# A change to a kernel

A Trainium2 kernel in raw Bass for eight cores. Each change is traced through the code before it is run; then its result is given, and at the end why.

## The inputs

From the reference program:

~~~python
D_MODEL = 1024
BATCH = 4
SEQ = 4096
DEPTH = 1
MEM_LEN = 256
FOX_HEAD_DIM = 64
FOX_WIDTH = D_MODEL // 2
FOX_HEADS = FOX_WIDTH // FOX_HEAD_DIM
HGRN_KDIM = 128
HGRN_VDIM = 128
HGRN_WIDTH = D_MODEL - FOX_WIDTH
HGRN_HEADS = HGRN_WIDTH // HGRN_VDIM
IN_COLS = 3 * FOX_WIDTH + FOX_HEADS + 4 * HGRN_WIDTH
XATTN_HEADS = 4
XATTN_HEAD_DIM = D_MODEL // XATTN_HEADS
D_FF = 2816
CONV_WIDTH = 3
Q_BLOCK = 128
HGRN_CHUNK = 64
LN_EPS = 1e-5
RMS_EPS = 1e-6
ALPHA = (2.0 * DEPTH) ** 0.25
BETA = (8.0 * DEPTH) ** -0.25
def setup_inputs(seed: int = 0) -> dict:
    key = jax.random.key(seed)
    ks = jax.random.split(key, 24)
    f32 = jnp.float32
    nrm = lambda k, shp, s: jax.random.normal(k, shp, f32) * s
    d_is = D_MODEL ** -0.5
    col_scale = jnp.concatenate([
        jnp.ones((2 * FOX_WIDTH,), f32), jnp.full((FOX_WIDTH,), BETA, f32),
        jnp.ones((FOX_HEADS + 2 * HGRN_WIDTH,), f32), jnp.full((HGRN_WIDTH,), BETA, f32),
        jnp.ones((HGRN_WIDTH,), f32)])
    kv_scale = jnp.concatenate([jnp.ones((D_MODEL,), f32), jnp.full((D_MODEL,), BETA, f32)])
    return {
        'x': nrm(ks[0], (BATCH, SEQ, D_MODEL), 1.0),
        'mem': nrm(ks[1], (BATCH, MEM_LEN, D_MODEL), 1.0),
        'w_in': nrm(ks[2], (DEPTH, D_MODEL, IN_COLS), d_is) * col_scale,
        'b_fox_f': jax.random.uniform(ks[3], (DEPTH, FOX_HEADS), f32, 1.0, 4.0),
        'hgrn_lb_logits': nrm(ks[4], (DEPTH + 1, HGRN_WIDTH), 0.5),
        'hgrn_norm_g': 1.0 + nrm(ks[5], (DEPTH, HGRN_WIDTH), 0.02),
        'w_out': nrm(ks[6], (DEPTH, D_MODEL, D_MODEL), d_is * BETA),
        'ln1_g': 1.0 + nrm(ks[7], (DEPTH, D_MODEL), 0.02),
        'ln1_b': nrm(ks[8], (DEPTH, D_MODEL), 0.02),
        'xa_wq': nrm(ks[9], (DEPTH, D_MODEL, D_MODEL), d_is),
        'xa_wkv': nrm(ks[10], (DEPTH, D_MODEL, 2 * D_MODEL), d_is) * kv_scale,
        'xa_wo': nrm(ks[11], (DEPTH, D_MODEL, D_MODEL), d_is * BETA),
        'ln2_g': 1.0 + nrm(ks[12], (DEPTH, D_MODEL), 0.02),
        'ln2_b': nrm(ks[13], (DEPTH, D_MODEL), 0.02),
        'ffn_w_up': nrm(ks[14], (DEPTH, D_MODEL, 2 * D_FF), d_is),
        'ffn_conv_w': nrm(ks[15], (DEPTH, CONV_WIDTH, 2 * D_FF), CONV_WIDTH ** -0.5),
        'ffn_conv_b': nrm(ks[16], (DEPTH, 2 * D_FF), 0.02),
        'ffn_w_down': nrm(ks[17], (DEPTH, D_FF, D_MODEL), D_FF ** -0.5 * BETA),
        'ln3_g': 1.0 + nrm(ks[18], (DEPTH, D_MODEL), 0.02),
        'ln3_b': nrm(ks[19], (DEPTH, D_MODEL), 0.02),
    }
~~~

## The kernel

This version passes the check below. Parts that the changes do not touch are left out, as marked.

~~~python
from contextlib import ExitStack
import numpy as np
import concourse.bass as bass
import concourse.mybir as mybir
from concourse.bass_utils import run_bass_kernel_spmd
F32 = mybir.dt.float32
BF16 = mybir.dt.bfloat16
AF = mybir.ActivationFunctionType
ALU = mybir.AluOpType
D = 1024
NCH = 8
TCTX = 4096
# ... lines 13 to 31 left out
C_N = 386
# ... lines 33 to 49 left out
        before = self.left.get(i)
# ... lines 51 to 69 left out
def build_program():
    nc = bass.Bass("TRN2", target_bir_lowering=False)
    dt_in = lambda n, sh: nc.dram_tensor(n, sh, F32, kind="ExternalInput").ap()
# ... lines 73 to 81 left out
    winB = dt_in("winB", [4, 128, NCH * 512])
# ... lines 83 to 86 left out
    cst_d = dt_in("cst", [128, C_N])
# ... lines 88 to 90 left out
    with ExitStack() as es:
        uid = [0]
        def T(n, sh, dt, stack=es):
            uid[0] += 1
            return stack.enter_context(nc.sbuf_tensor("sb%d_%s" % (uid[0], n), sh, dt))
        spare = {"engine": [], "pool": [], "sp": []}
        def signals(names, of="engine"):
            out = []
            for n in names.split():
# ... lines 100 to 104 left out
                out.append(Signal(sem, 1 if of == "engine" else 16, start, of))
            return out
        def stage(sigs, rings, pe, act, dve, pool, sp):
            run(nc, sigs, rings, pe, act, dve, pool, sp)
            for s in sigs:
                spare[s.of].append((s.sem, s.n))
# ... lines 111 to 113 left out
        cst = T("cst", [128, C_N], BF16)
        ones_v = T("ones_v", [128, 128], BF16)
        ones_1 = T("ones_1", [128, 128], BF16)
        lbt = T("lbt", [128, 16], F32)
        nbf = T("nbf", [128, 1], F32)
        ident = cst[:, C_ID:C_ID + 128]
        Ah = T("Ah", [128, NCH, 8], BF16)
        A = T("A", [128, NCH, TP], BF16)
# ... lines 122 to 125 left out
        def mix():
            with ExitStack() as es_m:
# ... lines 128 to 130 left out
                M = lambda n, sh, dt: T(n, sh, dt, es_m)
# ... lines 132 to 139 left out
                WB = [M("WB%d" % i, [128, NCH, 512], BF16) for i in range(2)]
# ... lines 141 to 159 left out
                vt = [M("vt%d" % i, [128, 8, 128], BF16) for i in range(2)]
# ... lines 161 to 166 left out
                kd = M("kd", [128, 1024], BF16)
                ktl = M("ktl", [128, 576], BF16)
                qr = M("qr", [128, 512], F32)
                qt = M("qt", [128, 514], BF16)
                qe = M("qe", [128, 514], BF16)
# ... lines 172 to 177 left out
                Sbf = M("Sbf", [128, 10, 128], BF16)
                stb = M("stb", [128, 512], BF16)
                sth = M("sth", [128, 2], BF16)
# ... lines 181 to 183 left out
                qh, gh, oh, lh = [M(n, [128, 4, 8], F32) for n in ("qh", "gh", "oh", "lh")]
                ohq = M("ohq", [128, 4, 8], BF16)
                assert nc.sbuf_base <= TOP - 5 * SLOT, nc.sbuf_base - TOP + 5 * SLOT
                sg = signals("lbexp misc init gate_ps gate_exp gate_log cums split t_ps ckd bkd wqd proj_ps proj s_ps p_exp pv scaled "
                             "rcp normed ot_ps ot_sb mh_d hs_ps sh_d ph_exp hv_ps hnorm ht_ps h_sb f_ps zed sig kfac cumd ends tails "
                             "tail_e kdec mids e_neg e_mid e_cum q_ps q_sb qtd ktld g_ps g_sb lgd kt_ps kdT_sb sc_ps scd st_ps "
                             "state state_b hsd ho_ps o_ps o_sb o_sq ss_ps ssl comb eu gained mixed hfin hfin_a hp_ps hp_sb")
                (lbexp, misc, init, gate_ps, gate_exp, gate_log, cums, split, t_ps, ckd, bkd, wqd, proj_ps, proj, s_ps, p_exp, pv, scaled,
                 rcp, normed, ot_ps, ot_sb, mh_d, hs_ps, sh_d, ph_exp, hv_ps, hnorm, ht_ps, h_sb, f_ps, zed, sig, kfac, cumd, ends, tails,
                 tail_e, kdec, mids, e_neg, e_mid, e_cum, q_ps, q_sb, qtd, ktld, g_ps, g_sb, lgd, kt_ps, kdT_sb, sc_ps, scd, st_ps, state,
                 state_b, hsd, ho_ps, o_ps, o_sb, o_sq, ss_ps, ssl, comb, eu, gained, mixed, hfin, hfin_a, hp_ps, hp_sb) = sg
                sp_s = signals("pp_in hmask_in", "sp")
                pp_in, hmask_in = sp_s
                po_s = signals("cst_in x_in0 x_in1 xh_in wa_in0 wa_in1 wb_in0 wb_in1 wff_in sel_in w_out_in", "pool")
                cst_in, x_in, xh_in, wa_in, wb_in, wff_in, sel_in, w_out_in = (po_s[0], po_s[1:3], po_s[3], po_s[4:6], po_s[6:8], po_s[8],
                                                                               po_s[9], po_s[10])
                sring, ring = Ring([0, 1, 2, 3]), Ring([])
                def flat(t):
                    return t[:].rearrange("p c n -> p (c n)")
                def chunks(t):
                    return t.rearrange("p (c s) -> p c s", s=64)
                def n_steps(n):
                    return 8 * (n % 4) + 8
                STEPS = [(n, s) for n in range(16) for s in range(n_steps(n))]
                FIRST = {n: t for t, (n, s) in reversed(list(enumerate(STEPS)))}
                def step(n, s):
                    j = n % 4
                    return s, max(0, 128 * (s - 8 * j - 4)), s >= 8 * j + 4
                plan, bank_of, busy = {}, {}, {6: [], 7: []}
                def do(t, *phase):
# ... lines 214 to 246 stand in the diff
                            do(t + 3, "split", ph[1])
                            if ph[1] % 2:
                                do(t + 4, "own", ph[1])
                        elif ph == ("turn", b):
                            do(t + 2, "wq", j)
                        elif ph == ("f", n, 0):
                            f0_at = t
                        elif ph == ("f", n, 1):
# ... lines 255 to 260 stand in the diff
                            else:
                                do(t + 1, "load_w")
                            if j == 0 and p < 3:
                                do(t + 14, "load_p", p + 1)
# ... lines 265 to 332 stand in the diff
                left = {}
                def take(e, phase, drained, *event):
                    b = bank_of[phase]
                    before = left.get(b)
                    left[b] = (drained, event)
                    if before:
                        e.wait_ge(*before[0].past(*before[1]))
                    return ps[b]
                def go(e, phases, t):
                    for ph in plan.get(t, ()):
                        if ph[0] in phases:
                            phases[ph[0]](e, *ph[1:])
# ... lines 345 to 347 left out
                def pool_load(e, n, k):
                    e.wait_ge(*(g_ps.past(n - 1) if k else f_ps.past(n - 1, 0)))
                    e.dma_start(out=flat(xb[k]), in_=xP[2 * (n % 4) + k]).then_inc(*x_in[k](n))
                def pool_load_p(e, p):
                    if p >= 2:
                        e.wait_ge(*proj_ps.past("vi", 4 * (p - 2) + 3, 1, 1))
                        e.wait_ge(*g_ps.past(4 * (p - 2) + 3))
                    e.dma_start(out=flat(WA[p % 2]), in_=winA[p]).then_inc(*wa_in[p % 2](p))
                    e.dma_start(out=flat(WB[p % 2]), in_=winB[p]).then_inc(*wb_in[p % 2](p))
                def pool_load_w(e):
                    e.wait_ge(*g_ps.past(15))
                    e.dma_start(out=flat(W), in_=w_outP).then_inc(*w_out_in())
# ... lines 360 to 378 left out
                def pool_keys_decayed(e, n):
                    if n:
                        e.wait_ge(*kt_ps.past(n - 1))
                    e.wait_ge(*tail_e.past(n))
                    e.wait_ge(*kfac.past(n))
                    e.tensor_tensor(out=kd[:], in0=R1[:], in1=R2[:], op=ALU.mult).then_inc(*kdec(n))
                def pool_states(e, n, k):
                    a, b = ((1, 5), (5, 9), (9, 10))[k]
                    e.wait_ge(*state.past(n, (3, 7, 8)[k]))
                    if k == 0 and n:
                        e.wait_ge(*o_ps.past(n - 1))
                        e.wait_ge(*ho_ps.past(n - 1))
                    e.tensor_copy(out=Sbf[:, a:b, :], in_=Sal[:, a:b, :]).then_inc(*state_b(n, k))
                def pool_mixed(e, n):
                    p, j = n // 4, n % 4
                    e.wait_ge(*gained.past(n))
                    e.tensor_tensor(out=A[:, 4 + p, SEG * j + 2:SEG * j + SEG], in0=osb[:], in1=gf[n % 2][:],
                                    op=ALU.mult).then_inc(*mixed(n))
                def pool(e):
# ... lines 398 to 406 stand in the diff
                        e.memset(V1[i][:, :, :, 64:65], 1.0).then_inc(*init(i))
                    phases = {"load": pool_load, "load_p": pool_load_p, "load_w": pool_load_w, "mh": pool_mh, "kf": pool_keys,
                              "kd": pool_keys_decayed, "sb": pool_states, "mixed": pool_mixed}
                    for t in TICKS:
                        go(e, phases, t)
                    e.wait_ge(*w_out_in.past())
                def pe_scores(e, t):
                    n, s = STEPS[t]
                    p, j = n // 4, n % 4
                    kt, off, diag = step(n, s)
                    if s == 0:
                        e.wait_ge(*proj.past("q", n))
# ... lines 419 to 437 left out
                    if diag:
                        for x in range(2):
                            h = 2 * p + x
                            e.matmul(ps[i[x]][:, 0:512 - off], sel[:, 128 * h:128 * h + 128], F2[j][:, off:512], start=False, stop=False)
                            e.matmul(ps[i[x]][:, 0:128], ident, cst[:, C_TRI:C_TRI + 128], start=False, stop=True).then_inc(*s_ps(t, x))
                def pe_values(e, t):
# ... lines 444 to 451 left out
                    if s >= 8 * j:
                        e.wait_ge(*proj.past("vi", n, (s - 8 * j) // 4, s % 4 // 2))
# ... lines 454 to 462 left out
                def pe_gate(e, b):
                    pt = take(e, ("gate", b), gate_exp, b)
# ... lines 465 to 470 left out
                def pe_decays_turned(e, b):
                    take(e, ("turn", b), ckd, *(("q", b) if b % 2 == 0 else (b,)))
                    pt = pb[bank_of["turn", b]]
                    if b == 0:
                        e.wait_ge(*cst_in.past())
# ... lines 476 to 483 left out
                def pe_key(e, n, k):
                    p = n // 4
                    pt = take(e, ("k", n, k), proj, "k", n, k)
# ... lines 487 to 492 left out
                def pe_value(e, n, k, half):
                    p = n // 4
                    pt = take(e, ("vi", n, k, half), proj, "vi", n, k, half)
# ... lines 496 to 499 left out
                    mm.then_inc(*proj_ps("vi", n, k, half))
                def pe_forget(e, n, k):
                    p = n // 4
                    pt = take(e, ("f", n, k), zed, n, k)
                    if n % 4 == 0 and k == 0:
                        e.wait_ge(*wb_in[p % 2].past(p))
                    for c in range(NCH):
                        mm = e.matmul(pt[:, :], WB[p % 2][:, c, 0:128], xb[k][:, c, :], start=(c == 0), stop=(c == NCH - 1))
                    mm.then_inc(*f_ps(n, k))
                def pe_query(e, n):
                    p = n // 4
                    pt = take(e, ("q", n), proj, "q", n)
                    for c in range(NCH):
                        mm = e.matmul(pt[:, :], WB[p % 2][:, c, 128:256], xb[1][:, c, :], start=(c == 0), stop=(c == NCH - 1))
                    mm.then_inc(*proj_ps("q", n))
                def pe_query_r(e, n):
                    p = n // 4
                    pt = take(e, ("qr", n), q_sb, n)
                    for c in range(NCH):
                        mm = e.matmul(pt[:, :], WB[p % 2][:, c, 256:384], xb[1][:, c, :], start=(c == 0), stop=(c == NCH - 1))
                    mm.then_inc(*q_ps(n))
                def pe_out_gate(e, n):
                    p = n // 4
                    pt = take(e, ("g", n), g_sb, n)
                    for c in range(NCH):
                        mm = e.matmul(pt[:, :], WB[p % 2][:, c, 384:512], xb[1][:, c, :], start=(c == 0), stop=(c == NCH - 1))
                    mm.then_inc(*g_ps(n))
                def pe_halo_projections(e, p):
                    pt = take(e, ("hp", p), hp_sb, p)
                    if p == 0:
                        e.wait_ge(*xh_in.past())
                    for k in range(3):
                        for c in range(NCH):
                            mm = e.matmul(pt[:, 8 * k:8 * k + 8], WB[p % 2][:, c, 128 + 128 * k:256 + 128 * k], xh[:, c, :], start=(c == 0),
                                          stop=(c == NCH - 1))
                    mm.then_inc(*hp_ps(p))
                def pe_out_turned(e, n):
                    take(e, ("ot", n), ot_sb, n)
                    pt = pb[bank_of["ot", n]]
# ... lines 539 to 542 left out
                def pe_halo_scores(e, p):
                    take(e, ("hs", p), sh_d, p)
# ... lines 545 to 549 left out
                def pe_halo_head(e, p, x):
                    pt = bank("hs", p)
# ... lines 552 to 555 left out
                def pe_halo_values(e, p):
                    pt = take(e, ("hv", p), hnorm, "o", p)
# ... lines 558 to 563 left out
                def pe_halo_turned(e, p):
                    take(e, ("ht", p), h_sb, p)
                    e.wait_ge(*hnorm.past("o", p))
                    e.transpose(pb[bank_of["ht", p]][:, 0:8], Onh[:], ident[0:8, 0:8]).then_inc(*ht_ps(p))
                def pe_keys_turned(e, n):
                    take(e, ("T", n), kdT_sb, n)
                    pt = pb[bank_of["T", n]]
                    e.wait_ge(*kdec.past(n))
                    for t in range(8):
                        mm = e.transpose(pt[:, 128 * t:128 * t + 128], kd[:, 128 * t:128 * t + 128], ident)
                    mm.then_inc(*kt_ps(n))
                def pe_chunk_scores(e, n):
                    pt = take(e, ("sc", n), scd, n)
                    e.wait_ge(*ktld.past(n))
                    e.wait_ge(*qtd.past("t", n))
                    for t in range(4):
                        mm = e.matmul(pt[:, 128 * t:128 * t + 128], ktl[:, 64 + 128 * t:192 + 128 * t], qt[:, 2 + 128 * t:130 + 128 * t])
                    mm.then_inc(*sc_ps(n))
                def pe_sum(e, n, s):
                    p = n // 4
                    pt = bank("st", n, s // 4)[:, 128 * (s % 4):128 * (s % 4) + 128]
                    v = vt[n % 2]
                    if s == 0:
                        for t in range(4):
                            r = slice(0, 128 if t < 3 else 64)
                            mm = e.matmul(pt, kdT[r, t, :], v[r, t, :], start=(t == 0), stop=(t == 3))
                    else:
                        c = 6 + s
                        r = slice(64 * (c % 2), 64 * (c % 2) + 64)
# ... lines 593 to 599 stand in the diff
                        mm = pe_sum(e, n, s)
                    if k == 2:
                        e.wait_ge(*qtd.past("t", n))
                        mm = e.matmul(bank("st", n, 2)[64:128, 256:258], ktl[:, 0:64], qt[:, 0:2])
                    mm.then_inc(*st_ps("e", n, k))
                def pe_sums_odd(e, n, k):
                    e.wait_ge(*st_ps.past("e", n, k))
                    for s in ((1, 3), (5, 7), (9,))[k]:
# ... lines 608 to 619 stand in the diff
                    e.wait_ge(*state_b.past(n, 2))
                    for m in range(8):
                        t = m // 2
                        if m % 2 == 0:
                            e.matmul(pt[:, 128 * t:128 * t + 128], vt[n % 2][:, 4 + t, :], stb[:, 128 * t:128 * t + 128], start=True,
                                     stop=False, skip_group_check=True)
                        mm = e.matmul(pt[:, 64 * m:64 * m + 64], Sbf[:, 2 + m, :], qe[:, 2 + 64 * m:66 + 64 * m], start=False,
                                      stop=True, skip_group_check=True)
                    mm.then_inc(*o_ps(n))
                def pe_squares(e, n):
                    pt = take(e, ("ss", n), ssl, n)
                    e.wait_ge(*o_sq.past(n))
                    e.matmul(pt[:, :], ones_v[:], osq[:]).then_inc(*ss_ps(n))
                def pe_final(e):
                    e.wait_ge(*hfin.past("q"))
                    e.matmul(ps[0][:, 0:32], ones_v[:], ohq[:].rearrange("p h q -> p (h q)")).then_inc(*ss_ps("h"))
                def pe(e):
                    left.clear()
                    phases = {"gate": pe_gate, "turn": pe_decays_turned, "k": pe_key, "vi": pe_value, "f": pe_forget, "q": pe_query,
                              "qr": pe_query_r, "g": pe_out_gate, "hp": pe_halo_projections, "ot": pe_out_turned, "hs": pe_halo_scores,
                              "hs_o": pe_halo_scores_odd, "hv": pe_halo_values, "ht": pe_halo_turned, "T": pe_keys_turned,
                              "sc": pe_chunk_scores, "st": pe_sums, "st_o": pe_sums_odd, "ho": pe_halo_out, "o": pe_out,
                              "ss": pe_squares, "fin": pe_final}
# ... lines 643 to 648 left out
                def act_exps(e, t):
# ... lines 650 to 654 left out
                    for x in range(2):
# ... lines 656 to 659 left out
                        e.activation(out=PT[no % NPT][:, 0:512 - off], in_=ps[sring.of.get((t, x), 0)][:, 0:512 - off], func=AF.Exp,
                                     scale=0.125, bias=Bk[j][:, kt, 2 * p + x:2 * p + x + 1]).then_inc(*p_exp(t, x))
                def act_gate(e, b):
# ... lines 663 to 667 left out
                    e.activation(out=spt[:], in_=bank("gate", b)[0:96, :], func=AF.Exp, bias=nbf[0:96, 0:1],
# ... lines 669 to 689 left out
                def act_ends(e, n):
                    e.wait_ge(*cumd.past(n))
                    if n >= 2:
                        e.wait_ge(*state.past(n - 2, 9))
                    e.activation(out=el[n % 2][:], in_=chunks(R3[:])[:, 6:16, 63], func=AF.Exp).then_inc(*ends(n))
                def act_tail(e, n):
                    e.wait_ge(*tails.past("e", n))
                    e.activation(out=R2[:], in_=R2[:], func=AF.Exp).then_inc(*tail_e(n))
                def act_neg(e, n):
                    e.wait_ge(*mids.past(n))
                    if n:
                        e.wait_ge(*ktld.past(n - 1))
                    e.activation(out=En[:], in_=R4[:], func=AF.Exp, scale=-1.0).then_inc(*e_neg(n))
# ... lines 703 to 707 left out
                def act_out_gate(e, n):
                    e.wait_ge(*g_sb.past(n))
                    if n >= 2:
                        e.wait_ge(*comb.past(n - 2))
# ... lines 712 to 714 left out
                def act_keys_turned(e, n):
# ... lines 716 to 718 left out
                    e.activation(out=kdT[:].rearrange("p t n -> p (t n)"), in_=pb[bank_of["T", n]][:, :], func=AF.Copy).then_inc(*kdT_sb(n))
# ... lines 720 to 724 left out
                def act_scale(e, n):
# ... lines 726 to 728 left out
                    e.activation(out=lm[:], in_=bank("ss", n)[:, :], func=AF.Ln, bias=RMS_EPS).then_inc(*ssl(n))
                def act_scaled(e, n):
                    e.wait_ge(*comb.past(n))
                    e.activation(out=lm[:], in_=lm[:], func=AF.Exp).then_inc(*eu(n))
# ... lines 733 to 737 left out
                def act_final(e):
# ... lines 739 to 744 left out
                    e.wait_ge(*comb.past("h"))
                    e.activation(out=qh[:], in_=qh[:], func=AF.Exp).then_inc(*eu("h"))
# ... lines 747 to 794 left out
                def dve_decays_turned(e, b):
# ... lines 796 to 812 left out
                    else:
# ... lines 814 to 817 left out
                        e.tensor_tensor(out=Bk[j][:], in0=ck[:, 0:n, :], in1=cqh[:, b:b + 1, :].broadcast_to([128, n, 8]),
                                        op=ALU.subtract).then_inc(*bkd("all", j))
                        e.wait_ge(*bkd.past("all", j))
                        e.tensor_scalar(out=Bk[j][:, 0:4, :], in0=Bk[j][:, 0:4, :], scalar1=pp[:, PP_MASK:PP_MASK + 1], scalar2=None,
                                        op0=ALU.add).then_inc(*bkd(j))
                def dve_key(e, n, k):
# ... lines 824 to 829 left out
                    e.tensor_copy(out=KT[p % 2][:, 512 * b:512 * b + 512], in_=bank("k", n, k)[:, :]).then_inc(*proj("k", n, k))
                def dve_value(e, n, k, half):
# ... lines 832 to 835 left out
                    if n >= 2 and k == 0 and half == 0:
                        e.wait_ge(*o_ps.past(n - 2))
                        e.wait_ge(*ho_ps.past(n - 2))
                    e.wait_ge(*proj_ps.past("vi", n, k, half))
# ... lines 840 to 843 left out
                    e.tensor_copy(out=vt[n % 2][:, t:t + 2, :], in_=src[:, :, 1, :]).then_inc(*proj("vi", n, k, half))
                def dve_query(e, n):
# ... lines 846 to 848 left out
                    e.tensor_copy(out=QT[n % 2][:], in_=bank("q", n)[:, :]).then_inc(*proj("q", n))
                def dve_forget(e, n, k):
# ... lines 851 to 854 left out
                    e.tensor_scalar(out=R1[:, 512 * k:512 * k + 512], in0=bank("f", n, k)[:, :], scalar1=-80.0, scalar2=None,
                                    op0=ALU.max).then_inc(*zed(n, k))
                def dve_query_r(e, n):
# ... lines 858 to 860 left out
                    e.tensor_copy(out=qr[:], in_=bank("qr", n)[:, :]).then_inc(*q_sb(n))
                def dve_out_gate(e, n):
                    e.wait_ge(*g_ps.past(n))
                    if n >= 2:
                        e.wait_ge(*mixed.past(n - 2))
                    e.tensor_scalar(out=gf[n % 2][:], in0=bank("g", n)[:, :], scalar1=-80.0, scalar2=None, op0=ALU.max).then_inc(*g_sb(n))
                def dve_halo_projections(e, p):
                    pt = bank("hp", p)
# ... lines 869 to 881 left out
                def dve_tails(e, n):
                    e.wait_ge(*cumd.past(n))
                    e.tensor_tensor(out=R2[:, 0:448], in0=R3[:, 447:448].broadcast_to([128, 448]), in1=R3[:, 0:448],
                                    op=ALU.subtract).then_inc(*tails("r", n))
                    ce = chunks(R3[:, 448:1024])
                    e.tensor_tensor(out=chunks(R2[:, 448:1024]), in0=ce[:, :, 63:64].broadcast_to([128, 9, 64]), in1=ce,
                                    op=ALU.subtract).then_inc(*tails("e", n))
                def dve_mids(e, n):
# ... lines 890 to 892 left out
                    e.tensor_tensor(out=chunks(R4[:]), in0=ce, in1=ce[:, :, 31:32].broadcast_to([128, 9, 64]),
                                    op=ALU.subtract).then_inc(*mids(n))
                def dve_ktl(e, n):
# ... lines 896 to 898 left out
                    e.wait_ge(*e_neg.past(n))
                    e.wait_ge(*kfac.past(n))
                    e.tensor_tensor(out=ktl[:], in0=R1[:, 448:1024], in1=En[:], op=ALU.mult).then_inc(*ktld(n))
                def dve_qt(e, n):
# ... lines 903 to 909 left out
                    e.tensor_tensor(out=qt[:, 0:2], in0=qh[:, p, 2 * j:2 * j + 2], in1=Ea[:, 0:2], op=ALU.mult)
                    e.tensor_tensor(out=qt[:, 2:514], in0=qr[:], in1=Ea[:, 2:514], op=ALU.mult).then_inc(*qtd("t", n))
                def dve_qe(e, n):
                    p, j = n // 4, n % 4
                    e.wait_ge(*e_cum.past(n))
                    if n:
                        e.wait_ge(*o_ps.past(n - 1))
                        e.wait_ge(*ho_ps.past(n - 1))
                    e.tensor_tensor(out=qe[:, 0:2], in0=qh[:, p, 2 * j:2 * j + 2], in1=Ec[:, 0:2], op=ALU.mult)
                    e.tensor_tensor(out=qe[:, 2:514], in0=qr[:], in1=Ec[:, 2:514], op=ALU.mult).then_inc(*qtd("e", n))
                def dve_chunk_scores(e, n):
# ... lines 921 to 923 left out
                    e.tensor_tensor(out=stb[:].rearrange("p (t n) -> p t n", n=128),
                                    in0=bank("sc", n)[:, :].rearrange("p (t n) -> p t n", n=128),
                                    in1=cst[:, C_HM:C_HM + 128].unsqueeze(1).broadcast_to([128, 4, 128]), op=ALU.mult).then_inc(*scd(n))
                def dve_states(e, n, k):
                    if k == 0:
                        e.wait_ge(*ends.past(n))
# ... lines 930 to 932 left out
                    for s in ((0, 1, 2, 3), (4, 5, 6, 7), (8, 9))[k]:
                        sums = bank("st", n, k)[:, 128 * (s % 4):128 * (s % 4) + 128]
                        dst = S0[:] if s == 9 else Sal[:, s + 1, :]
                        if s:
                            e.wait_ge(*state.past(n, s - 1))
                        elif n % 4:
                            e.wait_ge(*state.past(n - 1, 9))
                        else:
                            e.tensor_copy(out=dst, in_=sums).then_inc(*state(n, 0))
                            continue
                        e.scalar_tensor_tensor(out=dst, in0=Sal[:, s, :] if s else S0[:], scalar=el[n % 2][:, s:s + 1], in1=sums,
                                               op0=ALU.mult, op1=ALU.add).then_inc(*state(n, s))
                    if k == 2:
                        if n:
                            e.wait_ge(*ho_ps.past(n - 1))
                        e.tensor_tensor(out=sth[64:128, :], in0=bank("st", n, 2)[64:128, 256:258], in1=cst[64:128, C_HH:C_HH + 2],
                                        op=ALU.mult).then_inc(*hsd(n))
# ... lines 950 to 956 stand in the diff
                        e.wait_ge(*mixed.past(n - 1))
                    e.tensor_copy(out=osb[:], in_=bank("o", n)[:, :]).then_inc(*o_sb(n))
                def dve_combine(e, n):
                    e.wait_ge(*ssl.past(n))
                    e.wait_ge(*lgd.past(n))
                    e.scalar_tensor_tensor(out=lm[:], in0=lm[:], scalar=-0.5, in1=lg[n % 2][:], op0=ALU.mult,
                                           op1=ALU.subtract).then_inc(*comb(n))
                def dve_gain(e, n):
                    h = n // 4
                    e.wait_ge(*eu.past(n))
                    e.wait_ge(*o_sq.past(n))
# ... lines 968 to 992 left out
                def dve_out_turned(e, n):
                    p, j = n // 4, n % 4
                    e.wait_ge(*ot_ps.past(n))
                    e.tensor_copy(out=A[:, p, SEG * j + 2:SEG * j + SEG], in_=pb[bank_of["ot", n]][:, 0:512]).then_inc(*ot_sb(n))
                def dve_halo_scores(e, p):
                    e.wait_ge(*mh_d.past(p, 1))
                    e.wait_ge(*hs_ps.past(p, 1))
                    e.scalar_tensor_tensor(out=Mh[:], in0=bank("hs", p)[:, 0:448].rearrange("p (x k q) -> p x k q", x=2, q=8), scalar=0.125,
                                           in1=Mh[:], op0=ALU.mult, op1=ALU.add).then_inc(*sh_d(p))
                def dve_halo_norm(e, p):
                    o = bank("hv", p)[0:8, 0:130].rearrange("p (x n) -> p x n", x=2)
# ... lines 1004 to 1013 left out
                def dve_halo_turned(e, p):
                    e.wait_ge(*ht_ps.past(p))
                    e.tensor_copy(out=Ah[:, p, :], in_=pb[bank_of["ht", p]][:, 0:8]).then_inc(*h_sb(p))
                def dve_final(e):
                    e.wait_ge(*hfin.past("o", 15))
                    e.tensor_tensor(out=ohq[:], in0=oh[:], in1=oh[:], op=ALU.mult).then_inc(*hfin("q"))
                    e.wait_ge(*hfin_a.past("l"))
                    e.wait_ge(*hfin_a.past("lg"))
                    e.scalar_tensor_tensor(out=qh[:], in0=qh[:], scalar=-0.5, in1=lh[:], op0=ALU.mult, op1=ALU.subtract).then_inc(*comb("h"))
                    e.tensor_tensor(out=oh[:], in0=oh[:], in1=gh[:], op=ALU.mult).then_inc(*hfin("g"))
                    e.wait_ge(*eu.past("h"))
                    e.wait_ge(*hfin.past("g"))
                    for h in range(4):
                        d = e.scalar_tensor_tensor(out=Ah[:, 4 + h, :], in0=oh[:, h, :], scalar=pp[:, PP_NG + h:PP_NG + h + 1],
                                                   in1=qh[:, h, :], op0=ALU.mult, op1=ALU.mult)
                    d.then_inc(*hfin("A"))
                def dve(e):
# ... lines 1031 to 1040 left out
                    e.tensor_tensor(out=lbt[:, 4:8], in0=lbt[:, 8:12], in1=lbt[:, 12:16], op=ALU.add).then_inc(*misc("sum"))
                    e.wait_ge(*misc.past("sum"))
# ... lines 1043 to 1050 left out
                    phases = {"scan": dve_cumulate, "split": dve_gate_split, "own": dve_own, "turn_d": dve_decays_turned, "k_d": dve_key,
                              "vi_d": dve_value, "q_d": dve_query, "f_d": dve_forget, "qr_d": dve_query_r, "g_d": dve_out_gate,
                              "hp_d": dve_halo_projections, "sum": dve_sum, "tails": dve_tails, "mids": dve_mids, "ktl": dve_ktl,
# ... lines 1054 to 1065 left out
        def post(A, W):
# ... lines 1067 to 1104 left out
            st = [at("st%d" % i, [128, 8], F32, o_w + 18432 + 32 * i) for i in range(2)]
# ... lines 1106 to 1486 left out
            def dve_q(e, h):
                for dc, b in q_order:
# ... lines 1489 to 1492 left out
                    e.tensor_copy(out=QX[:, dc, c0:c0 + w], in_=ps[ring.of.get(("q", h, dc, b), 0)][:, 0:w]).then_inc(*q_sb(h, dc, b))
# ... lines 1494 to 1535 left out
def _host_inputs(x, mem, w_in, b_fox_f, hgrn_lb_logits, hgrn_norm_g, w_out, ln1_g, ln1_b, xa_wq, xa_wkv, xa_wo,
# ... lines 1537 to 1552 left out
    winB = np.stack([rows_of(win((2056, 0, 1544, 3080), p)) for p in range(4)])
# ... lines 1554 to 1565 left out
    cst = np.zeros((128, C_N), np.float32)
# ... lines 1567 to 1606 left out
~~~

## The check

Each version is built for the chip and then run in the instruction-level simulator with its race detector on. The run must end, and the outputs must be finite and agree with the reference within bounds. A version can fail by a data race, a semaphore race, a deadlock, NaN or inf, wrong values, a read of memory that it has not written, or a refusal by the build. The simulator fills memory that was never written with NaN and refuses most reads of bytes that still belong to an earlier tile.

## Change 1, to the kernel above

~~~diff
--- before.py
+++ after.py
@@ -214,33 +214,37 @@
                     plan.setdefault(t, []).append(phase)
                 def fill(t, hold, *phase):
                     while True:
-                        for b in (6, 7):
-                            if all(t + hold <= t0 or t >= t1 for t0, t1 in busy[b]):
-                                busy[b].append((t, t + hold))
-                                bank_of[phase] = b
-                                do(t, *phase)
-                                return t
+                        free = [b for b in busy if all(t + hold <= t0 or t >= t1 for t0, t1 in busy[b])]
+                        if free:
+                            b = min(free, key=lambda b: max([t1 for t0, t1 in busy[b] if t1 <= t], default=-100))
+                            busy[b].append((t, t + hold))
+                            bank_of[phase] = b
+                            do(t, *phase)
+                            return t
                         t += 1
-                gates_at = {}
+                gates_at, f_end, drain, lg_at = {}, {}, {}, {}
                 for n in range(16):
                     p, j = n // 4, n % 4
-                    begin = 80 * p + (-32, -12, 8, 24)[j] if n else -44
-                    length = (20, 20, 16, 24)[j] if n else 17
+                    begin = 80 * p + (-32, -12, 8, 24)[j] if n > 1 else (-28, -11)[n]
+                    length = (20, 20, 16, 24)[j] if n > 1 else (17, 17)[n]
                     a, b = 2 * j, 2 * j + 1
                     todo = [("gate", a)] if p == 0 else []
-                    todo += [("k", n, 0), ("vi", n, 0, 0), ("vi", n, 0, 1), ("f", n, 0)]
+                    todo += [("k", n, 0), ("vi", n, 0, 0), ("vi", n, 0, 1)] + ([("f", n, 0)] if n != 1 else [])
                     todo += [("turn", a), ("gate", b)] if p == 0 else []
-                    todo += [("k", n, 1), ("vi", n, 1, 0), ("vi", n, 1, 1), ("q", n), ("f", n, 1)]
+                    todo += [("k", n, 1), ("vi", n, 1, 0), ("vi", n, 1, 1), ("q", n)] + ([("f", n, 0)] if n == 1 else []) + [("f", n, 1)]
                     todo += [("turn", b)] if p == 0 else []
                     todo += [("hp", p)] if j == 0 else []
                     todo += [("qr", n), ("g", n)]
                     t = begin
                     for i, ph in enumerate(todo):
                         t = max(t, begin + i * length // len(todo))
+                        if ph[0] == "f" and n:
+                            t = max(t, f_end[n - 1] + 11)
                         if ph[0] == "turn":
                             t = max(t, gates_at[ph[1]] + (5 if ph[1] % 2 else 4))
                         t = fill(t, 1, *ph)
                         do(t + 1, ph[0] + "_d", *ph[1:])
+                        drain[ph] = t + 1
                         if ph[0] == "gate":
                             gates_at[ph[1]] = t
                             do(t + 2, "scan", ph[1])
@@ -255,6 +259,7 @@
                             f_at = t + 1
                         elif ph == ("g", n):
                             do(t + 2, "lg", n)
+                            lg_at[n] = t + 2
                             if n < 15:
                                 do(f0_at + 1, "load", n + 1, 0)
                                 do(t + 1, "load", n + 1, 1)
@@ -265,68 +270,88 @@
                     bundle_end = t + 1
                     if n:
                         assert bundle_end <= FIRST[n] + 1, (n, bundle_end, FIRST[n])
-                    t = f_at
+                    f_end[n] = f_at
+                on = {}
+                def put(t, *phase):
+                    on[phase] = t
+                    do(t, *phase)
+                    return t
+                def behind(t, *phase):
+                    return max(t, on.get(phase, -100) + 1)
+                for n in range(16):
+                    t = f_end[n]
                     for i, ph in enumerate(("s1", "s2", "s3", "s4")):
-                        do(t + 1 + i, ph, n)
-                    do(t + 5, "kf", n)
-                    do(t + 5, "sum", n)
-                    do(t + 6, "tails", n)
-                    do(t + 6, "ends", n)
-                    do(t + 7, "mids", n)
-                    do(t + 7, "tail_e", n)
-                    do(t + 8, "kd", n)
-                    do(t + 8, "e_neg", n)
-                    do(t + 9, "e_pos", n)
-                    do(t + 9, "ktl", n)
-                    do(t + 10, "qt", n)
-                    do(t + 11, "qe", n)
-                    gates_at[n, "T"] = t + 11
-                for n in range(16):
-                    t = fill(gates_at[n, "T"], 1, "T", n)
-                    do(t + 1, "T_d", n)
-                    c = fill(t + 1, 1, "sc", n)
-                    do(c + 1, "sc_d", n)
-                    x = fill(t + 2, 2, "st", n, 0)
-                    do(x + 1, "st_o", n, 0)
-                    do(x + 2, "st_d", n, 0)
-                    do(x + 3, "sb", n, 0)
-                    x = fill(x + 1, 2, "st", n, 1)
-                    do(x + 1, "st_o", n, 1)
-                    do(x + 2, "st_d", n, 1)
-                    do(x + 3, "sb", n, 1)
-                    x = fill(x + 1, 5, "st", n, 2)
-                    do(x + 1, "st_o", n, 2)
-                    do(x + 2, "st_d", n, 2)
-                    do(x + 3, "sb", n, 2)
-                    do(x + 4, "ho", n)
-                    do(x + 5, "ho_d", n)
-                    t = fill(max(x + 5, c + 2), 1, "o", n)
-                    do(t + 1, "o_d", n)
-                    do(t + 2, "square", n)
-                    t = fill(t + 3, 1, "ss", n)
-                    do(t + 1, "ss_d", n)
-                    do(t + 2, "comb", n)
-                    do(t + 3, "eu", n)
-                    do(t + 4, "gain", n)
-                    do(t + 5, "mixed", n)
+                        t = put(behind(t + 1, "kd", n - 1) if ph == "s4" else t + 1, ph, n)
+                    put(t + 1, "kf", n)
+                    t = put(behind(t + 1, "e_pos", n - 1), "sum", n)
+                    put(behind(t + 1, "st_d", n - 2, 2), "ends", n)
+                    t = put(t + 1, "tails", n)
+                    t = put(behind(t + 1, "e_pos", n - 1), "mids", n)
+                    put(t, "tail_e", n)
+                    k = put(behind(t + 1, "T", n - 1), "kd", n)
+                    t = put(behind(t + 1, "ktl", n - 1), "e_neg", n)
+                    t = put(behind(t + 1, "qe", n - 1), "e_pos", n)
+                    t = put(max(behind(t, "st", n - 1, 2), behind(t, "sc", n - 1)), "ktl", n)
+                    t = put(t + 1, "qt", n)
+                    q = put(max(behind(t + 1, "ho", n - 1), behind(t + 1, "o", n - 1)), "qe", n)
+                    x = fill(k + 3, 1, "T", n)
+                    on["T", n] = x
+                    x = put(behind(x + 1, "st_o", n - 1, 2), "T_d", n)
+                    c = fill(max(x, t + 1), 1, "sc", n)
+                    on["sc", n] = c
+                    put(behind(c + 1, "o", n - 1), "sc_d", n)
+                    x += 1
+                    for i in range(3):
+                        x = fill(x, 1, "st", n, i)
+                        on["st", n, i] = x
+                        put(x, "st_o", n, i)
+                        put(behind(x + 1, "sb", n - 1, i), "st_d", n, i)
+                        assert on["st_d", n, i] == x + 1
+                        y = x + 2
+                        if i == 0:
+                            y = max(behind(y, "o", n - 1), behind(y, "ho", n - 1))
+                        put(y, "sb", n, i)
+                        x += 1
+                    y = fill(max(x + 1, on["sb", n, 0] + 1, q + 1), 1, "ho", n)
+                    on["ho", n] = y
+                    put(y + 1, "ho_d", n)
+                    t = fill(max(x + 3, c + 2, q + 1), 1, "o", n)
+                    on["o", n] = t
+                    t = put(behind(t + 1, "mixed", n - 1), "o_d", n)
+                    assert t == on["o", n] + 1
+                    t = put(behind(t + 1, "ss", n - 1), "square", n)
+                    t = fill(t + 1, 1, "ss", n)
+                    on["ss", n] = t
+                    t = put(behind(t + 1, "gain", n - 1), "ss_d", n)
+                    t = put(t + 1, "comb", n)
+                    t = put(t + 1, "eu", n)
+                    t = put(t + 1, "gain", n)
+                    put(t + 1, "mixed", n)
                     t = fill(FIRST[n] + n_steps(n) + 2, 1, "ot", n)
                     do(t + 1, "ot_d", n)
+                for n in range(1, 16):
+                    assert drain["f", n, 0] > max(on["kd", n - 1], on["ktl", n - 1]), (n, drain["f", n, 0], on["kd", n - 1], on["ktl", n - 1])
+                    assert drain["qr", n] > on["qe", n - 1], (n, drain["qr", n], on["qe", n - 1])
+                    if n > 1:
+                        assert drain["vi", n, 0, 0] > max(on["o", n - 2], on["ho", n - 2])
+                        assert drain["g", n] > on["mixed", n - 2] and lg_at[n] > on["comb", n - 2]
+                    assert on["comb", n] > lg_at[n] and on["qt", n] > drain["qr", n], n
                 for p in range(4):
                     t = FIRST[4 * p + 3] + 6
                     do(t - 2, "mh", p)
-                    t = fill(t, 2, "hs", p)
-                    do(t + 1, "hs_o", p)
-                    do(t + 2, "hs_d", p)
-                    do(t + 3, "hx", p)
-                    t = fill(t + 5, 1, "hv", p)
+                    t = fill(t, 1, "hs", p)
+                    do(t, "hs_o", p)
+                    do(t + 1, "hs_d", p)
+                    do(t + 2, "hx", p)
+                    t = fill(t + 4, 1, "hv", p)
                     do(t + 1, "hv_d", p)
                     t = fill(t + 2, 1, "ht", p)
                     do(t + 1, "ht_d", p)
                 t = max(plan) + 1
                 do(t, "fin")
-                FILLS = ("gate", "turn", "k", "vi", "q", "f", "hp", "qr", "g", "T", "sc", "st", "o", "ss", "ot", "hs", "hv", "ht")
+                FILLS = ("gate", "turn", "k", "vi", "q", "f", "hp", "qr", "g", "T", "sc", "st", "o", "ss", "ot", "hs", "hv", "ht", "ho")
                 for t in plan:
-                    plan[t] = sorted(plan[t], key=lambda ph: ph[0] in FILLS)
+                    plan[t] = sorted(plan[t], key=lambda ph: 2 if ph[0] in ("st_o", "hs_o") else 1 if ph[0] in FILLS else 0)
                 TICKS = range(min(plan), max(plan) + 1)
                 def bank(*phase):
                     return ps[bank_of[phase]]
@@ -398,9 +423,9 @@
                     e.dma_start(out=flat(wff), in_=wffP).then_inc(*wff_in())
                     e.dma_start(out=flat(xb[0]), in_=xP[0]).then_inc(*x_in[0](0))
                     e.dma_start(out=flat(WA[0]), in_=winA[0]).then_inc(*wa_in[0](0))
+                    e.dma_start(out=flat(WB[0]), in_=winB[0]).then_inc(*wb_in[0](0))
+                    e.dma_start(out=cst[:], in_=cst_d).then_inc(*cst_in())
                     e.dma_start(out=flat(xb[1]), in_=xP[1]).then_inc(*x_in[1](0))
-                    e.dma_start(out=cst[:], in_=cst_d).then_inc(*cst_in())
-                    e.dma_start(out=flat(WB[0]), in_=winB[0]).then_inc(*wb_in[0](0))
                     e.dma_start(out=flat(xh), in_=xhP).then_inc(*xh_in())
                     e.dma_start(out=sel[:], in_=selP).then_inc(*sel_in())
                     for i in range(2):
@@ -593,7 +618,7 @@
                         mm = e.matmul(pt, kdT[r, c // 2, :], v[r, c // 2, :])
                     return mm
                 def pe_sums(e, n, k):
-                    take(e, ("st", n, k), *((state, n, 4 * k + 3) if k < 2 else (hfin, "o", n)))
+                    take(e, ("st", n, k), *((state, n, 4 * k + 3) if k < 2 else (hsd, n)))
                     if k == 0:
                         e.wait_ge(*kdT_sb.past(n))
                     for s in ((0, 2), (4, 6), (8,))[k]:
@@ -608,12 +633,12 @@
                         mm = pe_sum(e, n, s)
                     mm.then_inc(*st_ps(n, k))
                 def pe_halo_out(e, n):
-                    pt = bank("st", n, 2)
+                    pt = take(e, ("ho", n), hfin, "o", n)
                     e.wait_ge(*hsd.past(n))
                     e.wait_ge(*state_b.past(n, 0))
                     e.wait_ge(*qtd.past("e", n))
-                    e.matmul(pt[:, 260:262], vt[n % 2][64:128, 3, :], sth[64:128, :], start=True, stop=False)
-                    e.matmul(pt[:, 260:262], Sbf[:, 1, :], qe[:, 0:2], start=False, stop=True).then_inc(*ho_ps(n))
+                    e.matmul(pt[:, 0:2], vt[n % 2][64:128, 3, :], sth[64:128, :], start=True, stop=False)
+                    e.matmul(pt[:, 0:2], Sbf[:, 1, :], qe[:, 0:2], start=False, stop=True).then_inc(*ho_ps(n))
                 def pe_out(e, n):
                     pt = take(e, ("o", n), o_sb, n)
                     e.wait_ge(*scd.past(n))
@@ -950,7 +975,7 @@
                 def dve_halo_out(e, n):
                     p, j = n // 4, n % 4
                     e.wait_ge(*ho_ps.past(n))
-                    e.tensor_copy(out=oh[:, p, 2 * j:2 * j + 2], in_=bank("st", n, 2)[:, 260:262]).then_inc(*hfin("o", n))
+                    e.tensor_copy(out=oh[:, p, 2 * j:2 * j + 2], in_=bank("ho", n)[:, 0:2]).then_inc(*hfin("o", n))
                 def dve_out(e, n):
                     e.wait_ge(*o_ps.past(n))
                     if n:
~~~

### Trace

1. The diff, hunk by hunk.
- `fill` chooses the least recently released of `busy` (banks 6, 7).
- `begin`, `length` and `todo` alter for n = 0 and 1, and for n = 1 `("f",1,0)` moves behind `q`. `f` gets a floor of `f_end[n-1]+11`.
- The state chain is replanned through `put`/`behind`. `st` holds its bank for 1 tick, with `st_o` in the same tick. `ho` becomes a fill of its own. Asserts are added.
- `hs` holds 1, `hs_o` is in the same tick, and the later halo phases come one tick sooner.
- `FILLS` gains `ho`, and `st_o`/`hs_o` sort last in a tick.
- Pool's first loads are reordered (WB, cst, xb[1]).
- `st` k=2 is released by `hsd`. `pe_halo_out` takes its own bank at columns 0:2, and `dve_halo_out` reads it there.

2. `fill`. The interval test over `busy[b]` is the old one, and only the choice among free banks differs. `max([...], default=-100)` is legal for an empty list. The `b` inside `fill` is local, so `a, b = 2*j, 2*j+1` outside is unharmed. Two fills of one tick never share a bank, so PE meets a bank's fills in tick order and `left[b]` chains them correctly.

3. Bundle ticks for n = 0: 16 items over 17 ticks from -28.
- `gate 0` is at -28, `turn 0` at -23 (floor -24), `gate 1` at -22, `turn 1` at -16 (floor -17).
- `f` k=1 is at -17, so `f_end[0]` = -16; `g` is at -13.

For n = 1 there are 15 items from -11.
- `f` k=0 has index 10, tick 0 (floor -5); k=1 is at 1, so `f_end[1]` = 2.
- `g` is at 4, so `bundle_end` 5 <= FIRST[1]+1 = 9.

For n = 2, `f` k=0 goes to 13 by the floor, `f_end` is 20 and `g` is at 22, with 23 <= 25. For n = 3, f0 is at 31 and `f_end` is 42. The asserts on `bundle_end` hold here.

4. Does moving `("f",1,0)` let a load overwrite xb[0] early? `pool_load(2,0)` waits `f_ps.past(1,0)`, and f0 is now the last reader of xb[0] in that bundle. The k=1 items and `q` read xb[1], and xb[1] waits `g_ps`. The Trainium skill's tensor engine page says matmuls complete in program order, so f0's increment covers the earlier readers. Closed by that wait.

5. State chain with F = `f_end[n]`, counted without collisions.
- s1..s4 F+1..4; kf and sum +5; ends and tails +6; mids and tail_e +7; kd and e_neg +8; e_pos and ktl +9; qt +10; qe +11.
- T +11, T_d +12, sc +12, st +13/14/15, st_d +14/15/16, sb +15/16/17.
- ho +17, o +19, o_d +20, ss +22, comb +24, mixed +27.

Spacing of F is 18, 18, 22, 20, 21, 17, 22 for the first trips, so the `behind` terms rarely bind.

6. The asserts over drains, by those ticks.
- n=2: drain f0 14 > ktl(1) 11; drain qr 22 > qe(1) 13; drain vi 11 > o(0) 3; drain g 23 > mixed(0) 11.
- n=3: drain f0 32 > ktl(2) 29; vi 28 > o(1) 21.
- n=6 (begin 88, `f_end[5]` 83): f0 at 94, drain 95 > 92; vi drain 90 > o(4) 81.
- n=7: vi drain 107 > o(5) 102.

Bank collisions may shift a fill by a tick or two, and the margins of 5 or more absorb that. Later pairs repeat with p. The tightest are f0 margins of 3, where kd and ktl are not fills; they would shift only through a `behind` that does not bind.

7. Could Pool run `sb` k=1 before the delayed k=0? `y` for i=0 is pushed only behind o(n-1) and ho(n-1). With spacing of at least 17, o(n-1) sits near F(n)+2 while sb(n,0) sits at F(n)+15. The order stays 0, 1, 2, so `state_b.past(n, 2)` in `pe_out` covers all three copies, and the o_ps/ho_ps waits at k=0 protect Sbf for k=1, 2.

8. `st` with hold 1: could another fill enter the bank before it is read? `st` and `st_o` are both at x, sorted so that `st_o` is last of tick x. The next fill of that bank is at x+1 or later and `take` waits `state(n,4k+3)`, the last DVE reader for k<2. For k=2 the last readers are state 8 and 9 and then `tensor_tensor ... bank("st", n, 2)[64:128, 256:258] ... hsd(n)`, emitted last in `dve_states`. Since `oh` no longer reads that bank, `hsd` is a sufficient release. `pe_sums_odd` still waits `st_ps.past("e", n, k)`, which separates the row tiles the Trainium skill's PSUM page warns about.

9. The new `ho` bank. The first matmul has `start=True` and the second `start=False`, both on columns 0:2; nothing else is open in the bank, and `take` waits the earlier drain. The release event `hfin("o", n)` is the reader's increment. sth is rewritten by DVE only after `ho_ps.past(n-1)`; ho(n-1) is at F(n-1)+17, ahead of st_d(n,2). vt[n%2] is rewritten after o_ps and ho_ps of n-2. Inputs: sth by `hsd`, Sbf by `state_b(n,0)`, qe by `qtd("e",n)`, each waited.

10. Does the tick order close a cycle? PE at tick t may wait for DVE or ACT drains of tick t; those wait for PE of t-1.
- DVE st_d x+1 needs `st_o` at x.
- ho is at least x_last+2, after hsd at x_last+1 and after sb(n,0).
- o is three ticks past the last increment of x, after sb(n,2) one tick past it.
- ktl shares a tick with e_pos but waits e_neg of the tick before; tail_e shares with mids and waits tails of the tick before.
- Within a tick `st_o` and `hs_o` come after the fills, and before the tick of `fin` DVE never needs PE of its own tick.

No cycle appears. Waits in the omitted lines are unaltered; their producers keep the old relative order by the `behind` terms.

11. `hs`: `hs_o` is last in tick t, `hs_d` at t+1 waits `hs_ps.past(p, 1)`, and the next fill of the bank waits `sh_d`. `hx` at t+2 and `hv` at t+4 keep the sequence. Other halo waits are left out but unchanged.

12. The initial loads have one semaphore each (`wb_in[0]`, `cst_in`, `x_in[1]`), so changing issue order moves no count. `turn` 0 waits `cst_in` and f(0,0) waits `wb_in`. `load_p(1)` now comes at about tick 2, still before n=4 at 48.

13. No fault was met. The riskiest new access is reuse of the `st` k=2 bank right after tick x, closed by the `hsd` wait in `take`; next is `ho`'s own bank, closed by `hfin("o", n)`. Remaining risk lies in a builder assert missed by a collision shift, or in an omitted wait. The forecast is a pass.

Verdict before the run: it passes the check (chance of passing: 84 in 100).

### Result

The version passed the check. It also gave the right result on a Trainium2 chip.

## Why change 1 passed

A near version deadlocked:

~~~text
DeadlockException: Deadlock detected!
simulate(): machine quiescent with 5 timeline(s) still parked — deadlock:
  Core 0: DVE waits for an instruction of its own.
  Core 0: DVE is stuck at I-11462 (EventSemaphore, just before kernel.py:856): s145_ktld (Sem146) is 0 and must be >= 1. DVE I-11467 (TensorTensor, kernel.py:902) would add 1, but comes 5 instructions after this wait, on the same engine; 15 more instructions would add to it.
[cut]
~~~

From that version to this one (the hunks that bear on the fault; 5 others are left out):

~~~diff
--- before.py
+++ after.py
@@ -223,14 +223,14 @@
                             return t
                         t += 1
-                gates_at = {}
+                gates_at, f_end, drain, lg_at = {}, {}, {}, {}
                 for n in range(16):
                     p, j = n // 4, n % 4
-                    begin = 80 * p + (-32, -12, 8, 24)[j] if n > 1 else (-20, -3)[n]
-                    length = (20, 20, 16, 24)[j] if n > 1 else (17, 10)[n]
+                    begin = 80 * p + (-32, -12, 8, 24)[j] if n > 1 else (-28, -11)[n]
+                    length = (20, 20, 16, 24)[j] if n > 1 else (17, 17)[n]
                     a, b = 2 * j, 2 * j + 1
                     todo = [("gate", a)] if p == 0 else []
-                    todo += [("k", n, 0), ("vi", n, 0, 0), ("vi", n, 0, 1), ("f", n, 0)]
+                    todo += [("k", n, 0), ("vi", n, 0, 0), ("vi", n, 0, 1)] + ([("f", n, 0)] if n != 1 else [])
                     todo += [("turn", a), ("gate", b)] if p == 0 else []
-                    todo += [("k", n, 1), ("vi", n, 1, 0), ("vi", n, 1, 1), ("q", n), ("f", n, 1)]
+                    todo += [("k", n, 1), ("vi", n, 1, 0), ("vi", n, 1, 1), ("q", n)] + ([("f", n, 0)] if n == 1 else []) + [("f", n, 1)]
                     todo += [("turn", b)] if p == 0 else []
                     todo += [("hp", p)] if j == 0 else []
@@ -239,8 +239,11 @@
                     for i, ph in enumerate(todo):
                         t = max(t, begin + i * length // len(todo))
+                        if ph[0] == "f" and n:
+                            t = max(t, f_end[n - 1] + 11)
                         if ph[0] == "turn":
                             t = max(t, gates_at[ph[1]] + (5 if ph[1] % 2 else 4))
                         t = fill(t, 1, *ph)
                         do(t + 1, ph[0] + "_d", *ph[1:])
+                        drain[ph] = t + 1
                         if ph[0] == "gate":
                             gates_at[ph[1]] = t
@@ -267,58 +271,78 @@
                     if n:
                         assert bundle_end <= FIRST[n] + 1, (n, bundle_end, FIRST[n])
-                    t = f_at
+                    f_end[n] = f_at
+                on = {}
+                def put(t, *phase):
+                    on[phase] = t
+                    do(t, *phase)
+                    return t
+                def behind(t, *phase):
+                    return max(t, on.get(phase, -100) + 1)
+                for n in range(16):
+                    t = f_end[n]
                     for i, ph in enumerate(("s1", "s2", "s3", "s4")):
-                        do(t + 1 + i, ph, n)
-                    do(t + 5, "kf", n)
-                    do(t + 5, "sum", n)
-                    do(t + 6, "tails", n)
-                    do(t + 6, "ends", n)
-                    do(t + 7, "mids", n)
-                    do(t + 7, "tail_e", n)
-                    do(t + 8, "kd", n)
-                    do(t + 8, "e_neg", n)
-                    do(t + 9, "e_pos", n)
-                    do(t + 9, "ktl", n)
-                    do(t + 10, "qt", n)
-                    do(t + 11, "qe", n)
-                    gates_at[n, "T"] = t + 11
-                for n in range(16):
-                    t = fill(gates_at[n, "T"], 1, "T", n)
-                    do(t + 1, "T_d", n)
-                    c = fill(t + 1, 1, "sc", n)
-                    do(c + 1, "sc_d", n)
-                    x = fill(t + 2, 2, "st", n, 0)
-                    do(x + 1, "st_o", n, 0)
-                    do(x + 2, "st_d", n, 0)
-                    do(x + 3, "sb", n, 0)
-                    x = fill(x + 1, 2, "st", n, 1)
-                    do(x + 1, "st_o", n, 1)
-                    do(x + 2, "st_d", n, 1)
-                    do(x + 3, "sb", n, 1)
-                    x = fill(x + 1, 5, "st", n, 2)
-                    do(x + 1, "st_o", n, 2)
-                    do(x + 2, "st_d", n, 2)
-                    do(x + 3, "sb", n, 2)
-                    do(x + 4, "ho", n)
-                    do(x + 5, "ho_d", n)
-                    t = fill(max(x + 5, c + 2), 1, "o", n)
-                    do(t + 1, "o_d", n)
-                    do(t + 2, "square", n)
-                    t = fill(t + 3, 1, "ss", n)
-                    do(t + 1, "ss_d", n)
-                    do(t + 2, "comb", n)
-                    do(t + 3, "eu", n)
-                    do(t + 4, "gain", n)
-                    do(t + 5, "mixed", n)
+                        t = put(behind(t + 1, "kd", n - 1) if ph == "s4" else t + 1, ph, n)
+                    put(t + 1, "kf", n)
+                    t = put(behind(t + 1, "e_pos", n - 1), "sum", n)
+                    put(behind(t + 1, "st_d", n - 2, 2), "ends", n)
+                    t = put(t + 1, "tails", n)
+                    t = put(behind(t + 1, "e_pos", n - 1), "mids", n)
+                    put(t, "tail_e", n)
+                    k = put(behind(t + 1, "T", n - 1), "kd", n)
+                    t = put(behind(t + 1, "ktl", n - 1), "e_neg", n)
+                    t = put(behind(t + 1, "qe", n - 1), "e_pos", n)
+                    t = put(max(behind(t, "st", n - 1, 2), behind(t, "sc", n - 1)), "ktl", n)
+                    t = put(t + 1, "qt", n)
+                    q = put(max(behind(t + 1, "ho", n - 1), behind(t + 1, "o", n - 1)), "qe", n)
+                    x = fill(k + 3, 1, "T", n)
+                    on["T", n] = x
+                    x = put(behind(x + 1, "st_o", n - 1, 2), "T_d", n)
+                    c = fill(max(x, t + 1), 1, "sc", n)
+                    on["sc", n] = c
+                    put(behind(c + 1, "o", n - 1), "sc_d", n)
+                    x += 1
+                    for i in range(3):
+                        x = fill(x, 1, "st", n, i)
+                        on["st", n, i] = x
+                        put(x, "st_o", n, i)
+                        put(behind(x + 1, "sb", n - 1, i), "st_d", n, i)
+                        assert on["st_d", n, i] == x + 1
+                        y = x + 2
+                        if i == 0:
+                            y = max(behind(y, "o", n - 1), behind(y, "ho", n - 1))
+                        put(y, "sb", n, i)
+                        x += 1
+                    y = fill(max(x + 1, on["sb", n, 0] + 1, q + 1), 1, "ho", n)
+                    on["ho", n] = y
+                    put(y + 1, "ho_d", n)
+                    t = fill(max(x + 3, c + 2, q + 1), 1, "o", n)
+                    on["o", n] = t
+                    t = put(behind(t + 1, "mixed", n - 1), "o_d", n)
+                    assert t == on["o", n] + 1
+                    t = put(behind(t + 1, "ss", n - 1), "square", n)
+                    t = fill(t + 1, 1, "ss", n)
+                    on["ss", n] = t
+                    t = put(behind(t + 1, "gain", n - 1), "ss_d", n)
+                    t = put(t + 1, "comb", n)
+                    t = put(t + 1, "eu", n)
+                    t = put(t + 1, "gain", n)
+                    put(t + 1, "mixed", n)
                     t = fill(FIRST[n] + n_steps(n) + 2, 1, "ot", n)
                     do(t + 1, "ot_d", n)
+                for n in range(1, 16):
+                    assert drain["f", n, 0] > max(on["kd", n - 1], on["ktl", n - 1]), (n, drain["f", n, 0], on["kd", n - 1], on["ktl", n - 1])
+                    assert drain["qr", n] > on["qe", n - 1], (n, drain["qr", n], on["qe", n - 1])
+                    if n > 1:
+                        assert drain["vi", n, 0, 0] > max(on["o", n - 2], on["ho", n - 2])
+                        assert drain["g", n] > on["mixed", n - 2] and lg_at[n] > on["comb", n - 2]
+                    assert on["comb", n] > lg_at[n] and on["qt", n] > drain["qr", n], n
                 for p in range(4):
                     t = FIRST[4 * p + 3] + 6
                     do(t - 2, "mh", p)
-                    t = fill(t, 2, "hs", p)
-                    do(t + 1, "hs_o", p)
-                    do(t + 2, "hs_d", p)
-                    do(t + 3, "hx", p)
-                    t = fill(t + 5, 1, "hv", p)
+                    t = fill(t, 1, "hs", p)
+                    do(t, "hs_o", p)
+                    do(t + 1, "hs_d", p)
+                    do(t + 2, "hx", p)
+                    t = fill(t + 4, 1, "hv", p)
                     do(t + 1, "hv_d", p)
                     t = fill(t + 2, 1, "ht", p)
~~~

The order on DVE was the risk. `dve_forget` overwrites R1, which `dve_ktl` of the bundle before reads (`in0=R1[:, 448:1024]`). Its wait is in left-out lines, but the message shows it: `s145_ktld` must be >= 1 just before that `tensor_scalar`, and the `ktl` that would add 1 comes 5 instructions later on DVE. DVE is in order, so a wait placed ahead of its own producer never ends. The code and the message give this rule.

The near version had `(-20, -3)[n]` and `(17, 10)[n]`. Bundle 0's `f` k=1 fell at -9, so `f_at` was -8 and `ktl` of bundle 0 sat at tick 1. Bundle 1's `f` k=0 fell at -1 and its drain at tick 0, one tick too early.

Here `f_end[0]` is -16, so `ktl` sits at -7. The floor `t = max(t, f_end[n - 1] + 11)` gives at least -5, and the moved phase lands at 0, drained at 1. In general a drain is at `f_end` + 12 or later and an uncollided `ktl` at + 9; `assert drain["f", n, 0] > max(on["kd", n - 1], on["ktl", n - 1])` checks that at build. The kernel before the change had `ktl` at -23 and that drain at -6.

The trace in hindsight. The forecast was right. Step 6 checked the order that the near version broke, f0's drain behind `ktl`, but its margin of 3 is for later bundles: it skipped n = 1, the pair that broke, where the drain at 1 is 8 ticks past `ktl` at -7. Step 10 rested on left-out waits, and its "by the `behind` terms" misses what orders the drains: they are not in `on`. The floor orders those of `f`, the start ticks place the others, and the asserts only check them.
Step 1, "`begin`, `length` and `todo` alter for n = 0 and 1": for n = 0 only `begin` alters (-44 to -28); `length` stays 17.
Step 12, "about tick 2": `g` at -13 plus 14 is tick 1.
The pass settles step 13's doubts: collision shifts tripped no assert, and no omitted wait closed a cycle in this run.

To carry over. When a change replans a software schedule that emits in-order engine queues, compare, for each wait whose producer is on the same engine, the planned tick of the wait with that of the producer, above all in the first bundles, whose start ticks are special.
